# A change to a kernel

A Trainium2 kernel in raw Bass. Each change is traced through the code before it is run; then its result is given, and at the end why.

## The inputs

From the reference program:

~~~python
D_MODEL = 2048
BATCH = 1
SEQ = 256
DEPTH = 1
CTX_LEN = 256
GRID_W = 64
CHUNK = 128
EPS = 1e-6
ADA_CHUNKS = 6
R_HEADS = 8
R_DK = 64
R_DV = 128
R_QK = R_HEADS * R_DK
R_WIDTH = R_HEADS * R_DV
ROPE_BASE = 10000.0
M_HEADS = 4
M_DK = 128
M_DV = 256
M_QK = M_HEADS * M_DK
M_WIDTH = M_HEADS * M_DV
M_CONV = 3
M_N_GATES = 2 * 2 * M_HEADS
P_HEADS = 8
P_NKEYS = 128
P_EXPERTS = P_NKEYS * P_NKEYS
P_DQ = 256
P_TOPK = 16
P_BLOCK = 128
IN_SPLITS = (R_QK, R_QK, R_WIDTH, R_WIDTH, M_QK, M_QK, M_WIDTH, M_WIDTH, M_N_GATES, D_MODEL, D_MODEL)
IN_COLS = 2 * R_QK + 2 * R_WIDTH + 2 * M_QK + 2 * M_WIDTH + M_N_GATES + 2 * D_MODEL
N_MEM = 256
NEG = -1e30
POOL_WINDOWS = (2, 4, 8, 16)
POOL_GROUPS = 4
POOL_GW = D_MODEL // 8
POOL_W = POOL_GROUPS * POOL_GW
SWA_CONFIGS = ((128, 1), (512, 4), (2048, 16))
SWA_GROUPS = 3
SWA_HPG = 4
SWA_HEADS = SWA_GROUPS * SWA_HPG
HEAD_DIM = 128
SWA_QKV = SWA_HEADS * HEAD_DIM
SWA_OUT = SWA_HPG * HEAD_DIM
BLK = 128
GLA_HEADS = 4
def setup_inputs(seed=0):
    out = dict(first_inputs(seed))
    for name, value in second_inputs(seed + 1).items():
        if name != "x":
            out[name + "_2"] = value
    return out
def setup_inputs(seed=0):
    import zlib
    import numpy as np
    out = dict(_drawn_inputs(seed))
    spreads = {}
    factors = {}
    for name, (base, spread) in spreads.items():
        noise = np.random.default_rng([zlib.crc32(name.encode()), seed]).standard_normal(out[name].shape)
        drawn = base * np.exp(spread * noise) if base else spread * noise
        out[name] = jnp.asarray(drawn.astype(out[name].dtype))
    for name, factor in factors.items():
        out[name] = (out[name] * factor).astype(out[name].dtype)
    return out
~~~

## The kernel

This version passes the check below. Parts that the changes do not touch are left out, as marked.

~~~python
from contextlib import ExitStack
import numpy as np
import concourse.bass as bass
from concourse import mybir
F32 = mybir.dt.float32
F32R = mybir.dt.float32r
U32 = mybir.dt.uint32
ALU = mybir.AluOpType
ACT = mybir.ActivationFunctionType
AX = mybir.AxisListType.X
ds = bass.ds
P = 128
T = 256
TB = T // P
# ... lines 15 to 20 left out
R_HEADS, R_DK, R_DV = 8, 64, 128
M_HEADS, M_DK, M_DV = 4, 128, 256
RQ, RK, RV, RG, MQ, MK, MV, MO, MG = 0, 512, 1024, 2048, 3072, 3584, 4096, 5120, 6144
# ... lines 24 to 46 left out
        self.eng, self.sem, self.n, self.moved = eng, sem, 0, 0
# ... lines 48 to 60 left out
    def sem(name):
        held.append(nc.alloc_semaphore(name=name))
        return held[-1]
    return sem
def shape_constants():
# ... lines 66 to 70 left out
    n_ax = R_DK // 4
# ... lines 72 to 74 left out
    rope = np.stack([np.cos(ang), np.sin(ang)], axis=1).reshape(T, -1)
# ... lines 76 to 99 left out
    return {
        "k_ident": np.eye(P, dtype=f), "k_rope": split(rope), "k_rel": split(rel), "k_pos": split(pos),
# ... lines 102 to 145 left out
def phase_opening(nc, e):
    ring, ps, io = e.ring, e.ps, e.io
    with ExitStack() as ctx:
        sem = phase_semaphores(nc, ctx)
        sb = lambda name, shape, dt=F32: ctx.enter_context(nc.sbuf_tensor(name, shape, dt))
        tb_done, cols_out, gates_in, gates_done = sem("tb_done"), sem("cols_out"), sem("gates_in"), sem("gates_done")
        split = e.split
        w_gate = e.lat[:, 0, 0:KB * N_GATES].rearrange("p (k n) -> p k n", n=N_GATES)
# ... lines 154 to 159 left out
        raw, xn = e.cxt[:, :, 0:D], e.lat[:, 1, 0:TB * D].rearrange("p (b d) -> p b d", b=TB)
# ... lines 161 to 170 left out
        stage_rows = e.lat[:, 0, 2 * CG:4 * CG].rearrange("p (h n) -> p h n", h=2)
# ... lines 172 to 189 left out
        bias_of = lambda s, a: e.cols_a[:, a * KB + s * STAGE_K:a * KB + (s + 1) * STAGE_K].rearrange("p (q i) -> p q i", q=2).unsqueeze(3).to_broadcast([P, 2, TILE_K, 2])
# ... lines 191 to 214 left out
        cond_acc = (e.lat[:, 0, LAT_COLS - CG:LAT_COLS], e.lat[:, 1, LAT_COLS - CG:LAT_COLS], e.lat[:, 1, 0:CG], sb("cond_acc", [P, CG])[:])
        ROWS_EACH = ADA2 // SUM_GROUPS
        pick = sb("cond_pick", [P, ROWS_EACH + SUM_M])
        cond_bias, cond_rows = e.lat[:, 0, RG:RG + CG], e.lat[:, 1, RG:RG + CG]
        group_rows = lambda j: slice(SUM_M * j, SUM_M * j + ROWS_EACH)
        bias_zero = sem("cond_bias_zero")
        gate_rows, gates_out, gates_turned = e.lat[0:2 * N_GATES, 0, 0:2 * T], sem("gates_out"), sem("gates_turned")
# ... lines 222 to 271 left out
        def _(act):
# ... lines 273 to 289 left out
            for f in range(PAIRS):
                act.wait_ge(x_turned, f + 1)
                act.activation(e.hT[:, 2 * f:2 * f + 2].rearrange("p k t -> p (k t)"), ps[:, 4 + f % 2], ACT.Copy).then_inc(x_out, 1)
# ... lines 293 to 310 left out
            def columns(c):
# ... lines 312 to 317 left out
                for j in range(width[c]):
# ... lines 319 to 322 left out
                    cols, at = (e.lat[:, j], first) if j < TB else (e.cxt[:, j - TB], at_context)
# ... lines 324 to 328 left out
                    act.activation(dst, src, ACT.Copy).then_inc(cols_out, 1)
# ... lines 330 to 338 left out
            for m in range(TILES):
# ... lines 340 to 343 left out
                if m == 2 * SLOTS:
                    act.wait_ge(gates_in, 16)
                    act.activation(w_gate_hi, w_gate, ACT.Copy).then_inc(gate_hi_ready, 1)
# ... lines 347 to 472 left out
        def _(dve):
# ... lines 474 to 524 left out
            for s in range(STAGES):
# ... lines 526 to 531 left out
                dve.scalar_tensor_tensor(e.scale1[:, here], e.ada[:, KB + s * STAGE_K:KB + (s + 1) * STAGE_K], 1.0,
                                         e.cols_a[:, 96 + s * STAGE_K:96 + (s + 1) * STAGE_K].unsqueeze(2).to_broadcast([P, STAGE_K, 2]),
# ... lines 534 to 568 left out
            step(dve.tensor_tensor(e.gates[:], both[:, :, 0], e.gate_bias[:].unsqueeze(1).to_broadcast([P, 4, N_GATES]), ALU.add))
# ... lines 570 to 583 left out
class WeightSplit:
# ... lines 585 to 592 left out
    def write_hi(self, act, ring, piece, m, halves=(0, 1)):
        slot, turn = piece
        ring.arrived(act, slot, turn)
        for h in halves:
            act.wait_ge(self.free, m * 2 + (h + 1))
            act.activation(self.hi[:, self.place(slot, h)], ring.tile[:, slot, h * self.HALF:(h + 1) * self.HALF], ACT.Copy).then_inc(self.hi_ready, 1)
# ... lines 599 to 646 left out
def phase_first_block(nc, e):
    ring, ps, io, lat, cxt = e.ring, e.ps, e.io, e.lat, e.cxt
    with ExitStack() as ctx:
        sem = phase_semaphores(nc, ctx)
        sb = lambda name, shape, dt=F32: ctx.enter_context(nc.sbuf_tensor(name, shape, dt))
        mix_at = next_place(nc)
        mix = sb("mixer_space", [P, 9216])
        y_split_at = nc.alloc_sbuf_tensor_at("y_split", [P, 2, KB, TB, P], F32R, offset=mix_at)
        split, M0 = e.split, e.split_tiles
        base, w_in = ring.turn, io["w_in"][0]
        G_COLS = ((GR, GR + CG, GR + 2 * CG), (GR + 3 * CG, GM, GM + CG, GM + 2 * CG, GM + 3 * CG))
        COLS = G_COLS[0] + (RG, RG + CG, MO, MO + CG) + G_COLS[1]
        N_COLS, N_OUT = len(COLS), D // CG
        N = N_COLS + 2 * N_OUT
        Y0, W0 = N_COLS, N_COLS + N_OUT
        SLOTS_ALL = N * SLOTS
        gate_r = lambda n: cxt[:, :, n * CG:(n + 1) * CG] if n < 3 else lat[:, :, RQ:RQ + CG]
        col_at = lambda c: MO_LAT + c - MO if MO <= c < MG else c
        gate_m = lambda n: lat[:, :, (RK, MQ, MK, RV)[n]:(RK, MQ, MK, RV)[n] + CG]
        cols_at = [gate_r(0), gate_r(1), gate_r(2)] + [lat[:, :, col_at(c):col_at(c) + CG] for c in COLS[3:7]] + [gate_r(3)] + [gate_m(n) for n in range(N_OUT)]
        cols_fn = [ACT.Sigmoid] * 3 + [ACT.Silu] * 2 + [ACT.Sigmoid] * 7
        GROUPS = N_COLS + 3 * N_OUT
        def group_of(m):
            c, t = divmod(m, SLOTS)
            if c < Y0:
                return c, t, SLOTS
            if c < W0:
                return Y0 + 2 * (c - Y0) + t // 2, t % 2, 2
# ... lines 675 to 681 stand in the diff
        dti = mix[:, 4096:5120].rearrange("p (i s t) -> p i s t", i=2, t=T)
        att = mix[:, 5120:6144].rearrange("p (i s t) -> p i s t", i=2, t=T)
        state = mix[:, 6144:7168].rearrange("p (h e) -> p h e", e=R_DV)
# ... lines 685 to 691 stand in the diff
        by_head = lambda ap, h: ap.rearrange("p b (h e) -> p b h e", h=h)
        sq_of = lambda ap, h: ap.rearrange("p (b h e) -> p b h e", b=TB, h=h)
        J, R, H = 2 * TB, 2 * M_HEADS, M_HEADS
        ew = mix[:, 0:2048].rearrange("p (i j t) -> p i j t", i=2, t=T)
        M = mix[0:R, 2048:2560].rearrange("p (d t) -> p d t", d=2)
        urow, pick = mix[0:R, 2560:3072], mix[0:R, 3072:4096].rearrange("p (r c) -> p r c", c=P)
        causal = mix[:, 4096:5120].rearrange("p (s c) -> p s c", s=TB)
        qT, kT = mix[:, 5120:6144].rearrange("p (h t) -> p h t", t=T), mix[:, 6144:8192].rearrange("p (h t) -> p h t", t=2 * T)
        mz, mu, mw, lf, gsum, us = (mix[:, 8480 + 32 * i:8512 + 32 * i].rearrange("p (j r) -> p j r", j=J) for i in range(6))
        em, den = mix[:, 8672:8688].rearrange("p (b r) -> p b r", b=TB), mix[:, 8688:8692].rearrange("p (b c) -> p b c", b=TB)
        m_stat, mctx = mix[:, 8692:8700].rearrange("p (b h) -> p b h", b=TB), mix[0:R, 8700:8701]
        ltri = mix[:, 8704:9088].rearrange("p (c n) -> p c n", n=P)
        mem_y, m_sq = lat[:, :, RV:RV + 1024], mix[:, 0:2048]
        hs = lambda tb, h: mem_y[:, tb, h * M_DV:(h + 1) * M_DV]
        seq = ((2, 3, 0, 1), (3, 2, 1, 0))
        convs = [(lat, MQ + h * P, h, qT[:, h]) for h in range(H)]
        convs += [(lat, MK + h * P, H + h, kT[:, h, 0:T]) for h in range(H)]
        convs += [(cxt, 1536 + h * P, H + h, kT[:, h, T:2 * T]) for h in range(H)]
        PER_SLOT = 3
        values = lambda j, h: (lat[:, j, MV + h * V_STRIDE:MV + (h + 1) * V_STRIDE] if j < TB else
                               cxt[:, j - TB, 2048 + h * V_STRIDE:2048 + (h + 1) * V_STRIDE])
        value_ones = [cols[:, :, at:at + H * V_STRIDE].rearrange("p b (h e) -> p b h e", e=V_STRIDE)[:, :, :, M_DV] for cols, at in ((lat, MV), (cxt, 2048))]
        max_rows = ps[:, 6:8, V_STRIDE:V_STRIDE + P]
        y_hi, y_lo = y_split_at[:, 0], y_split_at[:, 1]
        y_cols = lambda k: (RG if k < KB // 2 else MO_LAT - KB // 2 * P) + k * P
        m_hi = lambda k: e.hT_hi[:, k].rearrange("p (b t) -> p b t", b=TB)
        m_lo = lambda k: e.lat_split[:, :, y_cols(k):y_cols(k) + P]
        gt1 = lambda n: cxt[:, n, 1536:2048] if n < 2 else lat[:, n - 2, RV + CG:RV + 2 * CG]
        x_again = lambda n: lat[:, :, MV + n * CG:MV + (n + 1) * CG] if n < 2 else cxt[:, :, 2048 + (n - 2) * CG:2048 + (n - 1) * CG]
        prod = mix[:, 8192:9216].rearrange("p (b c) -> p b c", b=TB)
        h2 = e.h2 = nc.alloc_sbuf_tensor_at("h2_tokens", [P, TB, D], F32, offset=mix_at)
        e.h2_at = mix_at
        early_keys, early_shift = (lambda j: cxt[:, j, 0:HP // 2 * P]), (lambda j: lat[:, j, RK:RK + D // 2])
        scale2 = lambda n: lat[:, n // 2, MQ + n % 2 * CG:MQ + (n % 2 + 1) * CG]
        g2 = lambda n: cxt[:, n, 2 * CG:3 * CG] if n < 2 else lat[:, n - 2, RQ:RQ + CG]
# ... lines 727 to 729 left out
        HEAD_AT = [STATE_AT + 3 + h for h in range(R_HEADS)]
# ... lines 731 to 736 left out
        M_GATED = M_NORM + 3
        Y_AT = M_GATED + 1
        columns_at = lambda g: SLOTS * (g + 1) + (3 if g == 0 else 0)
        assert R_GATED[1] < columns_at(7) and Y_AT + FILLS // 2 < SLOTS * Y0
        turn_bank = (X, Y, X, Y, V, U, X, Y)
        m_fill_at = lambda f: SLOTS * (Y0 + f // 2 + 1) + 1
        fill_bank = lambda f: 4 + f % 4
        tables, m_tables, ltri_in, late_in = sem("ret_tables"), sem("m_tables"), sem("ltri_in"), sem("late_in")
        cols_out, out_done = sem("block_cols_out"), sem("block_out_done")
        ls_sems = tuple(sem(f"ls_{n}") for n in ("neg_abs", "exp", "one_plus", "ln"))
        expo_ready, dec_ready, rot_ready, kdec_ready, qdec_ready = sem("expo_ready"), sem("dec_ready"), sem("rot_ready"), sem("kdec_ready"), sem("qdec_ready")
        state_done, state_out, turn_done, turn_out = sem("state_done"), sem("state_out"), sem("turn_done"), sem("turn_out")
        dlog_ready, dexp_ready, att_done, att_ready = sem("dlog_ready"), sem("dexp_ready"), sem("att_done"), sem("att_ready")
        y_done, y_out = sem("ret_y_done"), sem("ret_y_out")
        centred, squared, var_ready, root_ready, normed = sem("hn_centred"), sem("hn_squared"), sem("hn_var"), sem("hn_root"), sem("hn_normed")
        conv_in, conv_ready, silu_out = sem("conv_in"), sem("conv_ready"), sem("silu_out")
        lf_ready, sums_done, u_ready, u_turned = sem("lf_ready"), sem("sums_done"), sem("u_ready"), sem("u_turned")
        max_ready, max_turned, m_ready, em_ready = sem("max_ready"), sem("max_turned"), sem("m_ready"), sem("em_ready")
        ones_ready = sem("value_ones")
        mrow_done, gap_ready, exp_ready = sem("mrow_done"), sem("gap_ready"), sem("exp_ready")
# ... lines 757 to 763 stand in the diff
                return turn_of(w_in[:, COLS[c]:COLS[c] + CG], slice(0, CG))
            if c < W0:
                cols = slice((c - Y0) * CG, (c - Y0 + 1) * CG)
                return [k_tile(io[w][0], s, cols) for w in ("w_ret_out", "w_mlstm_out") for s in range(2)]
            if c < N:
                return turn_of(io["w_out"][0], slice((c - W0) * CG, (c - W0 + 1) * CG))
            return turn_of(io["peer_query"][0], slice(0, CG))
        @block.sync
        def _(sp):
            sp.dma_start(rz, io["ret_decay"][0].rearrange("a h -> (a h)").partition_broadcast(P)).then_inc(tables, 16)
            sp.dma_start(rope, io["k_rope"]).then_inc(tables, 16)
            sp.dma_start(pos, io["k_pos"]).then_inc(tables, 16)
            sp.dma_start(rel, io["k_rel"]).then_inc(tables, 16)
            sp.dma_start(ltri, io["k_ltri"]).then_inc(ltri_in, 16)
            sp.dma_start(e.iota16[:], io["k_iota16"]).then_inc(early_in, 16)
            for c in range(1, N + 1):
                load_tiles(sp, ring, sources(c), base + c)
                if c == (R_NORM + SLOTS) // SLOTS:
                    sp.wait_ge(y_done, R_HEADS)
                    sp.dma_start(pick, io["k_pick"]).then_inc(m_tables, 16)
# ... lines 784 to 789 left out
                if c == W0 + 1:
                    sp.wait_ge(m_turned, FILLS)
                    for n in range(N_OUT):
                        cols = slice(n * CG, (n + 1) * CG)
                        sp.dma_start(scale2(n), e.mod_rows[0, 2 * D:3 * D][cols].partition_broadcast(P)).then_inc(early_in, 16)
                        sp.dma_start(g2(n), io["norm2_g"][0, cols].partition_broadcast(P)).then_inc(early_in, 16)
                    for j in range(2):
                        sp.dma_start(early_keys(j), io["peer_keys"][0].rearrange("h a k d -> k (h a) d")[:, j * HP // 2:(j + 1) * HP // 2]).then_inc(early_in, 16)
                        sp.dma_start(early_shift(j), e.mod_rows[0, D + j * D // 2:D + (j + 1) * D // 2].partition_broadcast(P)).then_inc(early_in, 16)
# ... lines 799 to 803 left out
        def _(pe):
# ... lines 805 to 811 left out
            def dense(m):
# ... lines 813 to 816 left out
                if c == W0:
                    pe.wait_ge(m_lo_out, 2 * (t + 1))
                for h, tb in ((0, 0), (1, 0)) if m >= SLOTS_ALL - LATE else ((0, 0), (0, 1), (1, 0), (1, 1)):
                    at = split.place(t, h)
                    if tb == 0 and h == 0:
                        pe.wait_ge(split.first_ready, M0 + m + 1)
                    elif tb == 0:
                        pe.wait_ge(ring.used, (base + c) * SLOTS + t + 1)
                    if first == 0 and h == 0 and g >= 2:
                        if g - 2 < N_COLS:
                            pe.wait_ge(cols_out, (g - 2) * TB + tb + 1)
                        else:
                            pe.wait_ge(out_done, (g - 2 - N_COLS) * TB + tb + 1)
                    for kk in range(split.HALF):
                        k = t * TILE_K + h * split.HALF + kk
                        hi, lo = lhs(m, k, tb)
                        out, w_hi, w_lo = ps[:, 2 * (g % 2) + tb], split.hi[:, at, kk], split.lo[:, at, kk]
                        begin, end = first == 0 and h == 0 and kk == 0, first == count - 1 and h == 1 and kk == split.HALF - 1
                        pe.matmul(out, hi, w_hi, start=begin, stop=False, skip_group_check=True)
                        pe.matmul(out, hi, w_lo, start=False, stop=False, skip_group_check=True)
                        mm = pe.matmul(out, lo, w_hi, start=False, stop=end, skip_group_check=True)
# ... lines 838 to 843 stand in the diff
                        mm = pe.matmul(ps[:, V + h // 4, (h % 4) * P:(h % 4 + 1) * P], kdec[:, tb, h].rearrange("p a n -> p (a n)"),
                                       cxt[:, tb, 512 + h * R_DV:512 + (h + 1) * R_DV], start=(tb == 0), stop=(tb == TB - 1))
                mm.then_inc(state_done, 1)
            def turn_qk(f):
                if f == 0:
                    pe.wait_ge(rot_ready, 1)
                if f == 4:
                    pe.wait_ge(qdec_ready, 2)
                    pe.wait_ge(state_out, 1)
                if f in (2, 3):
                    pe.wait_ge(turn_out, f - 1)
                if f in (6, 7):
                    pe.wait_ge(turn_out, f - 3)
                for a in range(2):
                    for tb in range(TB):
                        j = 2 * (f % 4) + a
                        src = rotated[:, tb, j * P:(j + 1) * P] if f < 4 else lat[:, tb, MO_LAT + j * P:MO_LAT + (j + 1) * P]
                        tr = pe.transpose(ps[:, turn_bank[f], a * T + tb * P:a * T + (tb + 1) * P], src, e.ident[:])
                tr.then_inc(turn_done, 1)
            def ret_scores(h):
                lo, pair = (h % 2) * R_DK, h // 2
# ... lines 865 to 868 left out
                for s in range(TB):
                    mm = pe.matmul(ps[:, X + h % 2, s * T:(s + 1) * T], turned[lo:lo + R_DK, 2 + pair // 2, pair % 2, s * P:(s + 1) * P],
                                   turned[lo:lo + R_DK, pair // 2, pair % 2, :], start=True, stop=True)
                mm.then_inc(att_done, 1)
            def ret_out(h):
# ... lines 874 to 876 left out
                for tb in range(TB):
                    out = ps[:, V + h % 2, tb * P:(tb + 1) * P]
                    for s in range(TB):
                        pe.matmul(out, att[:, h % 2, s, tb * P:(tb + 1) * P], lat[:, s, RV + h * R_DV:RV + (h + 1) * R_DV],
# ... lines 881 to 883 left out
            def gate_sums():
                pe.wait_ge(ltri_in, 16)
                pe.wait_ge(lf_ready, 1)
                pe.wait_ge(y_out, R_HEADS - 1)
                for d in range(2):
                    for at, j in enumerate(seq[d]):
                        out = ps[:, V, j * R + d * H:j * R + (d + 1) * H]
# ... lines 891 to 894 left out
            def turn_u():
                pe.wait_ge(u_ready, 1)
                pe.wait_ge(y_out, R_HEADS)
                for j in range(J):
                    tr = pe.transpose(ps[0:R, U, j * P:(j + 1) * P], us[:, j], e.ident[:])
                tr.then_inc(u_turned, 1)
            def turn_max():
                pe.wait_ge(max_ready, 1)
                for d in range(2):
                    for tb in range(TB):
                        at = 64 + (d * TB + tb) * R
                        tr = pe.transpose(ps[:, V, at:at + R], M[:, d, tb * P:(tb + 1) * P], e.ident[0:R, 0:R])
                tr.then_inc(max_turned, 1)
            def conv_turn(i):
                if i == 0:
                    pe.wait_ge(att_ready, R_HEADS)
# ... lines 911 to 913 left out
                for tb in range(TB):
                    at = i % PER_SLOT % 2 * T + tb * P
                    tr = pe.transpose(ps[:, X + i % PER_SLOT // 2, at:at + P], src[:, tb, col:col + P], e.ident[:])
# ... lines 917 to 927 left out
            def scores(h):
# ... lines 929 to 932 left out
                for j in range(J):
                    mm = pe.matmul(ps[:, X + j // 2, (j % 2) * T:(j % 2 + 1) * T], kT[:, h, j * P:(j + 1) * P], qT[:, h], start=True, stop=True)
                mm.then_inc(qk_done, 1)
            def numerator(n):
# ... lines 937 to 943 left out
                for tb in range(TB):
                    blocks = [j for j in range(J) if j >= TB or j == tb or (j > tb) == (d == 1)]
                    for i, j in enumerate(blocks):
                        begin, end = i == 0, i == len(blocks) - 1
                        weight = ew[:, n % 2, j, tb * P:(tb + 1) * P]
                        mm = pe.matmul(ps[:, V + tb, 0:V_STRIDE], weight, values(j, h), start=begin, stop=end, skip_group_check=True)
                mm.then_inc(num_done, 1)
            def turn_y(f):
# ... lines 952 to 955 left out
                for a in range(2):
                    for tb in range(TB):
                        k = 2 * f + a
                        tr = pe.transpose(ps[:, fill_bank(f), a * T + tb * P:a * T + (tb + 1) * P], lat[:, tb, y_cols(k):y_cols(k) + P], e.ident[:])
# ... lines 960 to 969 left out
            for m in range(SLOTS_ALL):
# ... lines 971 to 975 left out
                for h in range(R_HEADS):
                    if m == HEAD_AT[h] + 1:
                        ret_out(h)
                for h in range(R_HEADS):
# ... lines 980 to 1006 left out
        def _(act):
# ... lines 1008 to 1021 left out
                act.wait_ge(centred, use)
                act.activation(sq, y, ACT.Square).then_inc(squared, 1)
            def root(use, stat):
                act.wait_ge(var_ready, use)
                act.activation(stat, stat, ACT.Sqrt).then_inc(root_ready, 1)
            def copy_hi(f, turned_sem, at, out_sem):
                act.wait_ge(turned_sem, f + 1)
                for a in range(2):
                    x = act.activation(at(2 * f + a), ps[:, fill_bank(f), a * T:(a + 1) * T].rearrange("p (b t) -> p b t", b=TB), ACT.Copy)
                x.then_inc(out_sem, 1)
            def token_squares(n):
                if n == 0:
                    act.wait_ge(m_lo_out, FILLS)
                for tb in range(TB):
                    act.wait_ge(out_done, (2 * N_OUT + n) * TB + tb + 1)
                    act.activation(ps[:, 4 + tb], e.x[:, tb, n * CG:(n + 1) * CG], ACT.Square, accum_out=e.ss2[:, tb, n:n + 1])
            for m in range(SLOTS_ALL):
                if m + 1 < SLOTS_ALL:
                    split.write_hi(act, ring, ((m + 1) % SLOTS, base + (m + 1) // SLOTS), M0 + m + 1)
                for g in range(N_COLS):
                    if m == columns_at(g):
# ... lines 1043 to 1048 stand in the diff
                for f in range(8):
                    if m == TURN_AT[f]:
                        act.wait_ge(turn_done, f + 1)
                        act.activation(turned[:, f].rearrange("p a t -> p (a t)"), ps[:, turn_bank[f]], ACT.Copy,
                                       scale=R_DK ** -0.5 if f in (2, 3) else 1.0).then_inc(turn_out, 1)
                if m == STATE_AT + 1:
                    act.wait_ge(state_done, 1)
                    act.activation(state, ps[:, V:V + 2].rearrange("p b (h e) -> p (b h) e", e=R_DV), ACT.Copy).then_inc(state_out, 1)
                for h in range(R_HEADS):
                    if m == HEAD_AT[h] + 1:
                        act.wait_ge(y_done, h + 1)
                        act.activation(ret_y[:, :, h * R_DV:(h + 1) * R_DV], ps[:, V + h % 2, 0:T].rearrange("p (b e) -> p b e", b=TB),
                                       ACT.Copy).then_inc(y_out, 1)
                for h in range(R_HEADS):
                    if m == HEAD_AT[h] - 1:
                        act.wait_ge(dlog_ready, h + 1)
                        act.activation(dti[:, h % 2], dti[:, h % 2], ACT.Exp).then_inc(dexp_ready, 1)
                if m == LF_AT:
                    log_sigmoid_on_scalar(act, ls_sems, 2, mu, mw, lf)
                if m == R_NORM:
                    square(1, by_head(ret_y, R_HEADS), sq_of(r_sq, R_HEADS))
# ... lines 1070 to 1076 left out
                    act.wait_ge(m_ready, 1)
                    act.activation(em, em, ACT.Exp).then_inc(em_ready, 1)
                for n in range(R):
                    if m == T0 + n:
                        act.wait_ge(gap_ready, n + 1)
                        act.activation(ew[:, n % 2], ew[:, n % 2], ACT.Exp, scale=-1.0).then_inc(exp_ready, 1)
                if m == M_NORM:
                    square(2, by_head(mem_y, M_HEADS), sq_of(m_sq, M_HEADS))
                if m == M_NORM + 1:
                    root(2, m_stat)
                for f in range(FILLS):
                    if m == Y_AT + f // 2:
                        copy_hi(f, y_turned, lambda k: y_hi[:, k], y_hi_out)
                    if m == m_fill_at(f):
                        copy_hi(f, m_turned, m_hi, m_hi_out)
                for n in range(N_OUT - 1):
                    if m == tiles_at_end[Y0 + 2 * N_OUT + n] + 1:
                        token_squares(n)
            act.activation(ps[:, 6, 0:1], e.ident[:, 0:1], ACT.Sqrt)
        @block.vector
        def _(dve):
# ... lines 1098 to 1105 stand in the diff
                step(dve.tensor_tensor(o[:, :, :, 1], t2, cos, ALU.mult))
                step(dve.tensor_tensor(rotary_tmp, t1, sin, ALU.mult))
                dve.tensor_tensor(o[:, :, :, 1], o[:, :, :, 1], rotary_tmp, ALU.add).then_inc(rot_ready, 1)
            def decayed_keys():
                dve.wait_ge(dec_ready, 1)
                for d in range(2):
                    dve.scalar_tensor_tensor(kdec[:, :, :, d], cxt[:, :, 0:R_HEADS * R_DK].rearrange("p b (h n) -> p b h n", h=R_HEADS),
                                             R_DK ** -0.5, dec[:, d].unsqueeze(3).to_broadcast([P, TB, R_HEADS, R_DK]),
                                             ALU.mult, ALU.mult).then_inc(kdec_ready, 1)
            def decayed_queries():
                dve.wait_ge(rot_ready, 1)
                for d in range(2):
                    dve.tensor_tensor(qdec[:, :, :, d], rotated[:, :, 0:R_HEADS * R_DK].rearrange("p b (h n) -> p b h n", h=R_HEADS),
                                      dec[:, 2 + d].unsqueeze(3).to_broadcast([P, TB, R_HEADS, R_DK]), ALU.mult).then_inc(qdec_ready, 1)
            def decay_logs(h):
                if h == 0:
                    dve.wait_ge(state_done, 1)
                if h >= 2:
                    dve.wait_ge(att_ready, h - 1)
                step(dve.tensor_scalar(dti[:, h % 2], rel[:, :, 0:T], lg[:, h:h + 1], None, ALU.mult))
                dve.scalar_tensor_tensor(dti[:, h % 2], rel[:, :, T:2 * T], lg[:, R_HEADS + h:R_HEADS + h + 1], dti[:, h % 2],
                                         ALU.mult, ALU.add).then_inc(dlog_ready, 1)
            def weigh_ret(h):
# ... lines 1129 to 1137 left out
                dve.tensor_tensor(att[:, h % 2], ps[:, X + h % 2].rearrange("p (s t) -> p s t", s=TB), dti[:, h % 2],
                                  ALU.mult).then_inc(att_ready, 1)
            def centre(y, stat, width):
                step(dve.tensor_reduce(stat, y, AX, ALU.add))
                step(dve.tensor_scalar(stat, stat, 1.0 / width, None, ALU.mult))
                dve.tensor_tensor(y, y, stat.unsqueeze(3).to_broadcast(list(y.shape)), ALU.subtract).then_inc(centred, 1)
# ... lines 1144 to 1147 left out
            def normalise(use, y, stat):
                dve.wait_ge(root_ready, use)
                step(dve.reciprocal(stat, stat))
                step(dve.tensor_tensor(y, y, stat.unsqueeze(3).to_broadcast(list(y.shape)), ALU.mult))
# ... lines 1152 to 1157 left out
            def gate_sums():
# ... lines 1159 to 1161 left out
                step(dve.tensor_copy(gsum, ps[:, V, 0:J * R].rearrange("p (j r) -> p j r", j=J)))
                dve.tensor_tensor(by_dir(us), gates[:, :, :, 0], by_dir(gsum), ALU.subtract).then_inc(u_ready, 1)
            def running_max():
                dve.wait_ge(u_turned, 1)
                dve.wait_ge(y_done, R_HEADS)
                step(dve.tensor_copy(urow, ps[0:R, U]))
# ... lines 1168 to 1172 left out
            def floors():
                dve.wait_ge(max_turned, 1)
                for d in range(2):
                    for tb in range(TB):
                        at = (d * TB + tb) * R + d * H
                        step(dve.tensor_tensor(em[:, tb, d * H:(d + 1) * H], gsum[:, tb, d * H:(d + 1) * H], ps[:, V, 64 + at:64 + at + H], ALU.add))
                dve.tensor_scalar(em, em, -1.0, 85.0, ALU.mult, ALU.min).then_inc(m_ready, 1)
            def conv(i):
                _, _, r, dst = convs[i]
                dve.wait_ge(conv_in, (i // PER_SLOT + 1) * PER_SLOT)
                if i == 0:
                    dve.wait_ge(y_done, R_HEADS)
                at = i % PER_SLOT % 2 * T
                x = ps[:, X + i % PER_SLOT // 2, at:at + T]
# ... lines 1187 to 1199 left out
            def weigh(n):
# ... lines 1201 to 1207 left out
                dve.scalar_tensor_tensor(flat, ps[:, X:X + 2].rearrange("p b n -> p (b n)"), M_DK ** -0.5, flat, ALU.mult, ALU.mult).then_inc(weighed, 1)
            def divide(n):
# ... lines 1210 to 1213 left out
                raw = ps[:, V:V + TB, M_DV]
# ... lines 1215 to 1217 left out
                for tb in range(TB):
                    num, rec, out = ps[:, V + tb, 0:M_DV], den[:, 1, tb:tb + 1], hs(tb, h)
# ... lines 1220 to 1252 left out
            def scales():
                dve.wait_ge(early_in, 13 * 16)
# ... lines 1255 to 1258 left out
            dve.wait_ge(tables, 64)
            log_sigmoid_on_vector(dve, step, ls_sems, 1, rz, ru, rw, lg)
            wide = [P, 2, TB, R_HEADS]
            for d in range(2):
                x = dve.tensor_tensor(dec.rearrange("p (k d) b h -> p d k b h", d=2)[:, d],
                                      lg[:, d * R_HEADS:(d + 1) * R_HEADS].unsqueeze(1).unsqueeze(1).to_broadcast(wide),
                                      pos[:, :, 0:4].rearrange("p b (k d) -> p d k b", d=2)[:, d].unsqueeze(3).to_broadcast(wide), ALU.mult)
# ... lines 1266 to 1269 left out
            for m in range(SLOTS_ALL):
                for h in range(R_HEADS):
                    if m == HEAD_AT[h]:
                        weigh_ret(h)
                for h in range(R_HEADS):
# ... lines 1275 to 1287 left out
                if m == R_NORM:
                    dve.wait_ge(y_out, R_HEADS)
                    centre(by_head(ret_y, R_HEADS), r_stat, R_DV)
                if m == R_NORM + 1:
                    variance(1, sq_of(r_sq, R_HEADS), r_stat, R_DV)
                if m == R_NORM + 2:
                    normalise(1, by_head(ret_y, R_HEADS), r_stat)
                for i in range(2):
                    if m == R_GATED[i]:
                        dve.wait_ge(cols_out, (3 + i + 1) * TB)
                        gate = lat[:, :, RG + i * CG:RG + (i + 1) * CG]
# ... lines 1299 to 1315 left out
                if m == M_GATED:
                    dve.wait_ge(cols_out, 7 * TB)
                    dve.wait_ge(normed, 2)
                    gate = lat[:, :, MO_LAT:MO_LAT + 2 * CG]
# ... lines 1320 to 1367 left out
def phase_peer(nc, e):
    ring, ps, io, TOP = e.ring, e.ps, e.io, PEER_TOP
    with ExitStack() as ctx:
        sem = phase_semaphores(nc, ctx)
        sb = lambda name, shape, dt=F32: ctx.enter_context(nc.sbuf_tensor(name, shape, dt))
# ... lines 1373 to 1416 left out
        shift2 = lambda f: e.lat[:, f // 2, RK + f % 2 * CG:RK + (f % 2 + 1) * CG]
# ... lines 1418 to 1465 left out
        def _(sp):
# ... lines 1467 to 1481 left out
            for i, src in enumerate((io["final_g"], e.mod_rows[0, 3 * D:4 * D], io["g_pre_2"][0])):
                sp.dma_start(row(i), src.unsqueeze(0)).then_inc(rows_in, 16)
# ... lines 1484 to 1530 left out
        def _(pe):
# ... lines 1532 to 1640 left out
            for G in range(GROUPS):
# ... lines 1642 to 1686 left out
                for i in range(3):
                    if G == ROW_AT[i]:
# ... lines 1689 to 1693 left out
                        for b in range(FILLS_X):
                            mm = pe.matmul(ps[:, b], e.ident[32 * i:32 * i + 1, 32 * i:32 * i + 1].to_broadcast([1, P]), part(row(i), b), start=True, stop=True)
# ... lines 1696 to 1710 left out
        def _(act):
            step = e.act_step
            def copy_query(u):
# ... lines 1714 to 1721 left out
                act.activation(qT[:, u % 2, cols], ps[:, u % 2, cols], ACT.Copy).then_inc(q_out, 1)
            def copy_score(u):
# ... lines 1724 to 1726 left out
                act.activation(scores[:, i].rearrange("p b k -> p (b k)")[:, cols], ps[:, 2 + u % 2, cols], ACT.Copy).then_inc(s_out, 1)
            def copy_keys(n, f):
                act.wait_ge(turned, n + 1)
                act.activation(keysT[:, 4 * f:4 * f + 4].rearrange("p a k -> p (a k)"), ps[:, 4 + n % 2], ACT.Copy).then_inc(turned_out, 1)
            def copy_h2(n, tb, g):
                act.wait_ge(turned, n + 1)
                act.activation(e.hT[:, 4 * g:4 * g + 4, tb * P:(tb + 1) * P], ps[:, 4 + n % 2].rearrange("p (a t) -> p a t", a=4),
                               ACT.Copy).then_inc(turned_out, 1)
# ... lines 1735 to 1738 left out
            def copy_hi(tb, f):
# ... lines 1740 to 1742 left out
                if tb == 0 and f < EARLY:
                    act.activation(e.hT[:, 4 * f:4 * f + 4, P:2 * P], turned_xn, ACT.Copy).then_inc(full_out, 1)
                act.activation(e.hT_hi[:, 4 * f:4 * f + 4, tb * P:(tb + 1) * P], turned_xn, ACT.Copy).then_inc(hi_out, 1)
# ... lines 1746 to 1767 left out
            for G in range(GROUPS):
# ... lines 1769 to 1777 left out
                act.activation(share[:, first:first + 1], gelu[:, first:first + 1], ACT.Copy, scale=weight[:, first:first + 1]).then_inc(share_ready, 1)
                if G == GROUPS - 1:
                    act.wait_ge(share_ready, G + 1)
                    act.activation(diag[:, 2], e.ident[:], ACT.Copy, scale=share[:, first:first + 1]).then_inc(diag_ready, 1)
                    act.wait_ge(dot_done, first + 2)
                    step(act.activation(gelu[:, first + 1:first + 2], dots[:, first + 1:first + 2], ACT.Gelu))
                step(act.activation(share[:, first + 1:first + 2], gelu[:, first + 1:first + 2], ACT.Copy, scale=weight[:, first + 1:first + 2]))
                if G >= 2:
                    act.wait_ge(odd_added, G - 1)
                act.activation(diag[:, G % 2], e.ident[:], ACT.Copy, scale=share[:, first + 1:first + 2]).then_inc(diag_ready, 1)
# ... lines 1788 to 1797 left out
                for i in range(3):
                    if G == ROW_AT[i]:
# ... lines 1800 to 1802 left out
                        act.activation(spread[i], square_out, ACT.Copy).then_inc(rows_out, 1)
# ... lines 1804 to 1822 left out
                if 0 <= G - MEM_SCALE < TB:
                    j = G - MEM_SCALE
                    act.wait_ge(mem_inverse, 1)
                    act.activation(mem[j], mem[j], ACT.Copy, scale=mem_rstd[:, j:j + 1]).then_inc(mem_normed, 1)
                if 0 <= G - (MEM_TURN + 1) < KB // 2:
                    f = G - (MEM_TURN + 1)
                    act.wait_ge(mem_turned, f + 1)
                    act.activation(memT[:, 2 * f], ps[:, f % 2, 0:T], ACT.Copy, scale=e.cols_b[:, 72 + 2 * f:73 + 2 * f])
                    act.activation(memT[:, 2 * f + 1], ps[:, f % 2, T:2 * T], ACT.Copy, scale=e.cols_b[:, 73 + 2 * f:74 + 2 * f]).then_inc(mem_turned_out, 1)
                for n in range(N_KV):
                    if G == KV + (n + 1) * SLOTS * TB + 1:
                        act.wait_ge(kv_tb_done, n + 1)
                        act.wait_ge(ring.used, used_after((N + n + 1) * SLOTS, base))
                        for tb in range(TB):
                            act.activation(e.kv[:, tb, n * CG:(n + 1) * CG], ps[:, 2 * n + tb], ACT.Copy).then_inc(kv_out, 1)
# ... lines 1838 to 1858 left out
        def _(dve):
# ... lines 1860 to 1867 left out
            def pair_list(r):
                wide = [P, TOP, TOP]
                step(dve.tensor_tensor(pairs[:], top_now[:, 0].unsqueeze(2).to_broadcast(wide), top_now[:, 1].unsqueeze(1).to_broadcast(wide), ALU.add))
                top16(dve, step, pairs[:].rearrange("p i j -> p (i j)"), left[:], best, best_at)
                dve.tensor_tensor(weight[:, r * R_PICKS:(r + 1) * R_PICKS], best[:], best[:, 0:1].to_broadcast([P, TOP]), ALU.subtract).then_inc(shifted, 1)
# ... lines 1873 to 1881 left out
            def first_pick_numbers():
# ... lines 1883 to 1885 left out
                step(dve.tensor_tensor(sums.rearrange("p (i j) -> p i j", j=FIRST), top_now[:, 0, few].unsqueeze(2).to_broadcast(wide),
                                       top_now[:, 1, few].unsqueeze(1).to_broadcast(wide), ALU.add))
# ... lines 1888 to 1892 left out
                for a in range(2):
                    step(dve.tensor_tensor(ones, iota16[:, few].unsqueeze(1).to_broadcast(wide), half_f[:, a, few].unsqueeze(2).to_broadcast(wide), ALU.is_equal))
                    step(dve.tensor_tensor(ones, ones, top_key[:, a, few].unsqueeze(1).to_broadcast(wide), ALU.mult))
# ... lines 1896 to 1898 left out
            def pick_numbers(r):
# ... lines 1900 to 1904 left out
                for a in range(2):
                    step(dve.tensor_tensor(hot[:], iota16[:].unsqueeze(1).to_broadcast(wide), half_f[:, a].unsqueeze(2).to_broadcast(wide), ALU.is_equal))
                    step(dve.tensor_tensor(hot[:], hot[:], top_key[:, a].unsqueeze(1).to_broadcast(wide), ALU.mult))
# ... lines 1908 to 2045 left out
def phase_second_projection(nc, e):
    ring, ps, io, p2 = e.ring, e.ps, e.io, e.p2
    with ExitStack() as ctx:
        sem = phase_semaphores(nc, ctx)
        sb = lambda name, shape, dt=F32: ctx.enter_context(nc.sbuf_tensor(name, shape, dt))
# ... lines 2051 to 2097 left out
        tables, lr_in, gla_in, pool_in = sem("dist_in"), sem("lr_in"), sem("gla_tables"), sem("pool_tables")
# ... lines 2099 to 2113 left out
        def _(sp):
            def load_dist(g):
                sp.dma_start(dist[:], io["k_dist"][:, :, g * T:(g + 1) * T]).then_inc(tables, 16)
# ... lines 2117 to 2146 left out
        def _(pe):
            X, Y, V, U = 4, 5, 6, 7
# ... lines 2149 to 2178 left out
            def turn_qk(n):
# ... lines 2180 to 2182 left out
                for b in range(TB):
                    pe.transpose(ps[:, X, b * P:(b + 1) * P], p2[:, b, q_at(n):q_at(n) + P], e.ident[:])
                for b in range(TB):
                    tr = pe.transpose(ps[:, X, T + b * P:T + (b + 1) * P], key(n, b), e.ident[:])
# ... lines 2187 to 2195 left out
            def turn_ex(n):
                pe.wait_ge(exp_ready, TB * (n + 1))
                for b in range(TB):
                    for tb in range(b if n < NSWA else 0, TB):
                        tr = pe.transpose(ps[:, X, b * T + tb * P:b * T + (tb + 1) * P], sc[:, tb, b * P:(b + 1) * P], e.ident[:])
                tr.then_inc(ex_turned, 1)
            def low_rank():
                pe.wait_ge(lr_lo_ready, 1)
                for k in range(KB):
                    hi, lo = e.hT_hi[:, k], e.hT_lo[:, :, k]
                    pe.matmul(ps[0:16, V, 0:T], w_lr_hi[:, k], hi, start=(k == 0), stop=False)
                    pe.matmul(ps[0:16, V, 0:T], w_lr_lo[:, k], hi, start=False, stop=False)
                    mm = pe.matmul(ps[0:16, V, 0:T], w_lr_hi[:, k], lo, start=False, stop=(k == KB - 1))
                mm.then_inc(lr_done, 1)
            def decay_logits(h):
# ... lines 2211 to 2214 left out
                pe.matmul(ps[:, V, 0:T], w_alpha[:, h * P:(h + 1) * P], e.lrT[:], start=True, stop=True).then_inc(z_done, 1)
            def gla_turn(h):
# ... lines 2217 to 2220 left out
                for a, first in enumerate((CQ, CK)):
                    for tb in range(TB):
                        tr = pe.transpose(ps[:, V, a * T + tb * P:a * T + (tb + 1) * P], p2[:, tb, first + h * P:first + (h + 1) * P], e.ident[:])
                tr.then_inc(gla_turned, 1)
            def gla_scores(h):
# ... lines 2226 to 2228 left out
                for tb in range(TB):
                    tr = pe.transpose(ps[:, U, tb * P:(tb + 1) * P], rest(h)[:, tb * P:(tb + 1) * P], e.ident[:])
                tr.then_inc(kd_turned, 1)
                for tb in range(TB):
                    mm = pe.matmul(ps[:, V, tb * P:(tb + 1) * P], grow(h)[:, tb * P:(tb + 1) * P], shrink(h)[:, tb * P:(tb + 1) * P], start=True, stop=True)
                mm.then_inc(a_done, 1)
            def gla_states(h):
# ... lines 2236 to 2238 left out
                for c in range(NC - 1):
                    lo, out = (c % 2) * C, ps[:, V, DV:2 * DV] if c == 1 else ps[:, U, c // 2 * DV:(c // 2 + 1) * DV]
                    mm = pe.matmul(out, kd_tok(h)[lo:lo + C, c // 2], gla_v(h)[lo:lo + C, c // 2], start=True, stop=True)
                mm.then_inc(kv_done, 1)
            def gla_out(h):
                pe.wait_ge(state_ready, (NC - 1) * (h + 1))
                pe.wait_ge(pad_ready, h + 1)
                for tb in range(TB):
                    out = ps[:, U, tb * DV:(tb + 1) * DV]
# ... lines 2248 to 2252 left out
            def pool_mean(g):
# ... lines 2254 to 2258 left out
                for cb in range(2):
                    at = A_VAL + (2 * g + cb) * P
                    for tb in range(TB):
                        mm = pe.matmul(ps[:, X, cb * T:(cb + 1) * T], p2[:, tb, at:at + P], windows(g, tb), start=(tb == 0), stop=(tb == TB - 1))
# ... lines 2263 to 2305 left out
        def _(act):
            X, Y, U = 4, 5, 7
            def copy_out(n):
                act.wait_ge(o_done, n + 1)
                act.activation(p2[:, :, q_at(n):q_at(n) + P], ps[:, Y, 0:T].rearrange("p (b c) -> p b c", b=TB), ACT.Copy).then_inc(o_out, 1)
            def copy_qk(n):
# ... lines 2312 to 2314 left out
                act.activation(qk[:, 0:T], ps[:, X, 0:T], ACT.Copy, scale=SCALE)
                act.activation(qk[:, T:2 * T], ps[:, X, T:2 * T], ACT.Copy).then_inc(qk_out, 1)
# ... lines 2317 to 2321 left out
            def copy_ex(n):
# ... lines 2323 to 2325 left out
                if n < NSWA:
                    act.activation(exT[:, 0], ps[:, X, 0:T], ACT.Copy)
                    act.activation(exT[:, 1, P:T], ps[:, X, T + P:2 * T], ACT.Copy).then_inc(ex_out, 1)
                else:
                    act.activation(exT[:].rearrange("p s t -> p (s t)"), ps[:, X], ACT.Copy).then_inc(ex_out, 1)
# ... lines 2331 to 2338 left out
            for m in range(SLOTS_ALL):
                if m + 1 > EARLY:
                    split.write_hi(act, ring, ((m + 1) % SLOTS, base + (m + 1) // SLOTS), m + 1)
                if m == 2 * SLOTS + 1:
                    act.wait_ge(lr_in, 16)
                    act.activation(w_lr_hi, w_lr, ACT.Copy).then_inc(lr_hi_ready, 1)
# ... lines 2345 to 2362 left out
                for h in range(H):
# ... lines 2364 to 2374 left out
                    if m == GLA_AT[h] + 1:
                        act.wait_ge(kd_turned, h + 1)
                        act.activation(kd_tok(h), ps[:, U, 0:T].rearrange("p (b n) -> p b n", b=TB), ACT.Copy).then_inc(kd_out, 1)
                    if m == GLA_AT[h] + 3:
                        act.wait_ge(gla_o_done, h + 1)
                        act.activation(gla_v(h), ps[:, U].rearrange("p (b e) -> p b e", b=TB), ACT.Copy)
                        for tb in range(TB):
                            if h + tb:
                                act.wait_ge(gla_squared, TB * h + tb)
                            act.activation(junk, ps[:, U, tb * DV:(tb + 1) * DV], ACT.Square, accum_out=stat[:, h, tb:tb + 1]).then_inc(gla_squared, 1)
# ... lines 2385 to 2389 left out
                for g in range(G):
                    if m == POOL_AT[g]:
# ... lines 2392 to 2395 left out
                        act.activation(pooled_T[:], ps[:, X], ACT.Copy).then_inc(pooled_out, 1)
        @block.vector
        def _(dve):
            step = e.dve_step
            Y, V, U = 5, 6, 7
# ... lines 2401 to 2408 left out
            def scale_scores(n):
# ... lines 2410 to 2412 left out
                if n < NSWA:
                    dve.wait_ge(tables, 16 * (n // PER + 1))
# ... lines 2415 to 2453 left out
            for m in range(SLOTS_ALL):
# ... lines 2455 to 2478 left out
                if m == LR_AT:
                    dve.wait_ge(lr_done, 1)
                    dve.tensor_copy(e.lrT[:], ps[0:16, V, 0:T]).then_inc(lr_out, 1)
                for h in range(H):
                    if m == Z_AT[h]:
# ... lines 2484 to 2486 left out
                        step(dve.tensor_scalar(z, ps[:, V, 0:T], e.cols_b[:, 88 + h:89 + h], None, ALU.add))
# ... lines 2488 to 2491 left out
                    if m == Z_AT[h] + 2:
# ... lines 2493 to 2500 left out
                        last = by_chunk(u)[:, :, C - 1:C].to_broadcast([P, NC, C])
                        dve.tensor_tensor(by_chunk(rest(h)), last, by_chunk(u), ALU.subtract).then_inc(rest_ready, 1)
                    if m == GLA_AT[h]:
                        dve.wait_ge(gla_turned, h + 1)
                        dve.wait_ge(exps, 3 * H)
                        q, k = ps[:, V, 0:T], ps[:, V, T:2 * T]
                        if h >= 1:
                            dve.wait_ge(gla_o_done, h)
                        step(dve.tensor_copy(decay[:].unsqueeze(2), by_chunk(shrink(h))[:, :, C - 1:C]))
# ... lines 2510 to 2515 left out
                    if m == GLA_AT[h] + 1:
                        dve.wait_ge(a_done, h + 1)
                        both = lambda j: clip[:, j].unsqueeze(1).to_broadcast([P, TB, P])
                        step(dve.tensor_tensor(aT(h), ps[:, V, 0:T].rearrange("p (b n) -> p b n", b=TB), both(0), ALU.min))
                        dve.tensor_tensor(aT(h), aT(h), both(1), ALU.max).then_inc(a_ready, 1)
                    if m == GLA_AT[h] + 2:
                        dve.wait_ge(kv_done, h + 1)
                        for c in range(NC - 1):
                            kv = ps[:, V, DV:2 * DV] if c == 1 else ps[:, U, c // 2 * DV:(c // 2 + 1) * DV]
# ... lines 2525 to 2542 left out
                for g in range(G):
                    if m == POOL_AT[g] + 1:
                        dve.wait_ge(mix_done, g + 1)
                        dve.tensor_tensor(p2[:, :, A_VAL + g * W:A_VAL + (g + 1) * W], ps[:, Y].rearrange("p (b n) -> p b n", b=TB),
                                          pool_scale(g).unsqueeze(1).to_broadcast([P, TB, W]), ALU.mult).then_inc(mixed_ready, 1)
# ... lines 2548 to 2559 left out
def phase_second_merge(nc, e):
    ring, ps, io, p2 = e.ring, e.ps, e.io, e.p2
    with ExitStack() as ctx:
        sem = phase_semaphores(nc, ctx)
        sb = lambda name, shape: ctx.enter_context(nc.sbuf_tensor(name, shape, F32))
# ... lines 2565 to 2701 left out
        def _(act):
            def copy_hi(fill):
                act.wait_ge(turned, fill + 1)
                act.activation(hi_of(fill), bank_blocks(e, 6 + fill % 2), ACT.Copy).then_inc(hi_out, 1)
# ... lines 2706 to 2810 left out
def build(nc, io, out):
    with ExitStack() as ctx:
        sb = lambda name, shape, dt=F32: ctx.enter_context(nc.sbuf_tensor(name, shape, dt))
        rounded = lambda name, shape, at: nc.alloc_sbuf_tensor_at(name, shape, F32R, offset=at)
        sem = lambda name: ctx.enter_context(nc.semaphore(name))
        e = Shared()
        e.io, e.out = io, out
        e.ps = ctx.enter_context(nc.psum_tensor("banks", [P, 8, CG], F32))
# ... lines 2819 to 2830 left out
        e.dve_step = Steps(nc.vector, sem("dve_steps"))
# ... lines 2832 to 2839 left out
        with ExitStack() as block1:
            sb1 = lambda name, shape: block1.enter_context(nc.sbuf_tensor(name, shape, F32))
            lat_at = next_place(nc)
            e.lat = sb1("lat_cols", [P, TB, LAT_COLS])
# ... lines 2844 to 2847 left out
            with ExitStack() as proj:
# ... lines 2849 to 2852 left out
                e.chT_lo, e.ch_sum = ([t[:, tb, at:at + T] for tb, at in late] for t in (e.lat_split, e.lat))
# ... lines 2854 to 2882 left out
~~~

## The check

Each version is built for the chip and then run in the instruction-level simulator with its race detector on. The run must end, and the outputs must be finite and agree with the reference within bounds. A version can fail by a data race, a semaphore race, a deadlock, NaN or inf, wrong values, a read of memory that it has not written, or a refusal by the build. The simulator fills memory that was never written with NaN and refuses most reads of bytes that still belong to an earlier tile.

## Change 1, to the kernel above

~~~diff
--- before.py
+++ after.py
@@ -675,7 +675,7 @@
             return Y0 + 2 * N_OUT + c - W0, t, SLOTS
         tiles_at_end = {group_of(m)[0]: m + 1 for m in range(SLOTS_ALL)}
         X, Y, V, U = 4, 5, 6, 7
-        rotated, rotary_tmp = lat[:, :, RG:RG + 1024], mix[:, 0:1024].rearrange("p (b g n) -> p b g n", b=TB, n=32)
+        rotated, rotary_tmp = lat[:, :, RG:RG + 1024], ps[:, X:X + 2].rearrange("p k n -> p (k n)").rearrange("p (b g n) -> p b g n", b=TB, n=32)
         qdec = lat[:, :, MO_LAT:MO_LAT + 1024].rearrange("p b (h a n) -> p b h a n", a=2, n=R_DK)
         turned = mix[:, 0:4096].rearrange("p (f a t) -> p f a t", a=2, t=T)
         kdec = mix[:, 4096:6144].rearrange("p (b h a n) -> p b h a n", b=TB, h=R_HEADS, a=2)
@@ -685,7 +685,7 @@
         rel = mix[:, 7168:8192].rearrange("p (s c) -> p s c", s=TB)
         rope = mix[:, 8192:8320].rearrange("p (b c) -> p b c", b=TB)
         pos = mix[:, 8320:8328].rearrange("p (b c) -> p b c", b=TB)
-        dec = mix[:, 8328:8392].rearrange("p (c b h) -> p c b h", b=TB, h=R_HEADS)
+        rope_bank, dec = ps[:, V, 0:2 * R_DK].rearrange("p (b c) -> p b c", b=TB), ps[:, V, 2 * R_DK:3 * R_DK].rearrange("p (c b h) -> p c b h", b=TB, h=R_HEADS)
         rz, ru, rw, lg = (mix[:, 8392 + 16 * i:8408 + 16 * i] for i in range(4))
         r_stat, r_sq = mix[:, 8456:8472].rearrange("p (b h) -> p b h", b=TB), mix[:, 0:2048]
         ret_y = lat[:, :, RQ:RQ + 1024]
@@ -757,7 +757,7 @@
         qk_done, weighed, num_done, h_ready = sem("qk_done"), sem("weighed"), sem("num_done"), sem("h_ready")
         y_ready, y_turned, y_hi_out, y_lo_out = sem("y_ready"), sem("y_turned"), sem("y_hi_out"), sem("y_lo_out")
         merged, m_turned, m_hi_out, m_lo_out = sem("merged"), sem("m_turned"), sem("m_hi_out"), sem("m_lo_out")
-        early_in = sem("early_in")
+        early_in, rope_out = sem("early_in"), sem("rope_out")
         block = ctx.enter_context(nc.Block())
         def sources(c):
             if c < Y0:
@@ -838,6 +838,7 @@
                     if tb == TB - 1:
                         mm.then_inc(split.free, 1)
             def states():
+                pe.wait_ge(qdec_ready, 2)
                 pe.wait_ge(kdec_ready, 2)
                 for h in range(R_HEADS):
                     for tb in range(TB):
@@ -1043,6 +1044,8 @@
                         columns(g)
                 if m == 0:
                     log_sigmoid_on_scalar(act, ls_sems, 1, ru, rw, lg)
+                    act.wait_ge(tables, 64)
+                    act.activation(rope_bank, rope, ACT.Copy).then_inc(rope_out, 1)
                 if m == 2:
                     act.wait_ge(expo_ready, 1)
                     act.activation(dec, dec, ACT.Exp).then_inc(dec_ready, 1)
@@ -1098,8 +1101,9 @@
             step = e.dve_step
             def rotary():
                 v = lat[:, :, RQ:RQ + 2 * R_HEADS * R_DK].rearrange("p b (h a n) -> p b h a n", a=2, n=32)
-                cos, sin = (rope[:, :, c:c + 32].unsqueeze(2).to_broadcast([P, TB, 2 * R_HEADS, 32]) for c in (0, 32))
+                cos, sin = (rope_bank[:, :, c:c + 32].unsqueeze(2).to_broadcast([P, TB, 2 * R_HEADS, 32]) for c in (0, 32))
                 t1, t2, o = v[:, :, :, 0], v[:, :, :, 1], rotated.rearrange("p b (g a n) -> p b g a n", a=2, n=32)
+                dve.wait_ge(rope_out, 1)
                 step(dve.tensor_tensor(o[:, :, :, 0], t1, cos, ALU.mult))
                 step(dve.tensor_tensor(rotary_tmp, t2, sin, ALU.mult))
                 step(dve.tensor_tensor(o[:, :, :, 0], o[:, :, :, 0], rotary_tmp, ALU.subtract))
~~~

### Trace

1. The hunks in order.
- `rotary_tmp` moves from `mix[:, 0:1024]` to PSUM banks X and Y (4 and 5).
- New `rope_bank` is `ps[:, V, 0:128]`; `dec` moves from `mix[:, 8328:8392]` to `ps[:, V, 128:192]`; V is bank 6.
- New semaphore `rope_out`.
- `states` on TensorE gains `pe.wait_ge(qdec_ready, 2)`.
- ScalarE at `m == 0` waits `tables` 64, copies `rope` to `rope_bank`, increments `rope_out`.
- `rotary` takes `cos` and `sin` from `rope_bank` and waits `rope_out` 1.

2. Shapes. `ps` is `[P, 8, CG]` fp32, and `ps[:, X + h % 2, s * T:(s + 1) * T]` with s up to 1 needs 512 columns, a full 2 KiB bank. Two banks give 1024 columns, b=2, g=16, n=32, equal to the old `mix[:, 0:1024]`. `rope_bank` has 128 columns, [P, 2, 64], as `mix[:, 8192:8320]` has. `dec` has 64 columns, [P, 4, 2, 8]. The ranges 0:128 and 128:192 are disjoint.

3. Operand legality in `rotary`. The Trainium skill, "PSUM — Partial Sum Buffer", allows a VectorE instruction at most one tensor input from PSUM. `t1`, `t2` and `o` lie in `lat` (SBUF).
- `(t1, cos)`, `(t2, sin)`, `(t2, cos)`, `(t1, sin)`: one PSUM input each.
- `(o, rotary_tmp)` twice: one PSUM input.
The outputs into `rotary_tmp` are fp32, a 4-byte write. The `dec` product reads `lg` and `pos` from `mix`. `decayed_keys` reads `cxt` and `dec`, `decayed_queries` reads `rotated` and `dec`. Every printed operand is legal.

4. First write of `rope_bank`. Four DMAs (`rz`, `rope`, `pos`, `rel`) add 16 each to `tables`, so 64 means all landed. The copy then raises `rope_out` from 0 to 1, its only increment, and `rotary` waits for 1 before its first read. No cycle arises: `tables` needs only the first four DMAs of the sync queue. Read after write is closed.

5. TensorE overwriting bank 6. `states` writes `ps[:, V + h // 4, (h % 4) * P:...]`: h=0 covers 0:128 (`rope_bank`), h=1 covers 128:256 (`dec`), h=7 is bank 7. `kdec_ready` 2 covers both `dec` reads of `decayed_keys`; the new `qdec_ready` 2 covers both of `decayed_queries`, which itself waits `rot_ready` 1, raised by the last `rotary` instruction after its `step` chain. The ScalarE accesses precede through `rope_out` and `dec_ready`. These hazards are ordered.

6. TensorE overwriting banks 4 and 5. `turn_bank` is X, Y, X, Y, V, U, X, Y. f=0 waits `rot_ready` 1 before writing X, and f=1 to 7 follow on the same queue. The instruction that raises `rot_ready` is the last reader of `rotary_tmp`. `dense` writes `2 * (g % 2) + tb`, banks 0 to 3 only. `rotary_tmp` is safe here.

7. ScalarE copy against the VectorE write of `dec`, both in bank 6 on all 128 partitions. The same page of the Trainium skill states that two engines in one bank and quadrant collide even on disjoint columns. ScalarE runs `log_sigmoid_on_scalar(act, ls_sems, 1, ru, rw, lg)`, the `tables` wait, then the copy. VectorE runs `dve.wait_ge(tables, 64)`, `log_sigmoid_on_vector(...)`, then the two `tensor_tensor` writes into `dec`. Is there an edge between the copy and those writes? The copy's only signal is `rope_out`, and its only waiter is inside `rotary`. No wait on it stands between `log_sigmoid_on_vector` and the `for d in range(2)` loop. The `ls_sems` handshake ends, on the ScalarE side, before the copy is issued, so it cannot report the copy's completion. In the other direction the copy waits only on `tables`; `expo_ready` is waited at `m == 2`, after it. The call of `rotary` is in lines left out. If it follows the `dec` loop, nothing orders a ScalarE write to columns 0:128 against a VectorE write to columns 128:192, and both are released by the end of the same handshake.

8. The other placement. Suppose `rotary` were reached through a printed call before the `dec` loop: the printed lines 1258 to 1265 contain none, so the first case is the one the code supports. A second pair remains as well. `act.activation(dec, dec, ACT.Exp)` at `m == 2` reads and writes bank 6 after `expo_ready` 1 alone, while `rotary` reads `cos` and `sin` from bank 6 after `rope_out` 1 alone. `dec_ready` is waited in `decayed_keys`, not in `rotary`, and ScalarE has no printed wait on `rot_ready`. Unless the unprinted call order places `decayed_keys` first, or raises `expo_ready` after `rotary`, this pair is unordered too.

9. Weighing. Shapes, operands, semaphore counts and every TensorE overwrite close. No bytes are shared without order, but bank 6 is touched by ScalarE and VectorE with no semaphore between them: first the `rope_bank` copy against the `dec` writes (step 7), which no schedule orders, then possibly the Exp against `rotary` (step 8). The forecast is a data race reported as a PSUM bank conflict on bank 6, provided the detector guards by bank.

Verdict before the run: it fails with a data race (chance of passing: 30 in 100).

### Result

The version failed with a data race.

~~~text
PsumBankConflict: PSUM bank conflict (core 0): DVE WRITE(banks) and the earlier Activation WRITE(banks) both use PSUM bank 6, partitions 0-31, and nothing orders them: the earlier instruction is Activation instruction #182 and engine DVE is only synchronized with Activation instructions through #181.
Prior Instruction I-6769 : ACT Activation wait:S[ret_tables]>=64 out=[dt.float32@banks_set+3072:[[4096, 128], [1, 128]]] in=[dt.float32@mixer_space_set+8192:[[9216, 128], [1, 128]], 0, 1, 0] func=ActivationFunctionType.Copy  update:S[rope_out]++1
Current Instruction I-7388 : DVE TensorTensor wait:S[dve_steps]>=142 out=[dt.float32@banks_set+3200:[[4096, 128], [32, 2], [1, 16]]] in=[dt.float32@mixer_space_set+8440:[[9216, 128], [0, 2], [0, 2], [1, 8]], dt.float32@mixer_space_set+8320:[[9216, 128], [2, 2], [4, 2], [0, 8]]] op=AluOpType.mult 
~~~

## Trying a fix

Step 7 found it: Activation #182, the copy into `rope_bank` (+3072), and DVE I-7388, a `dec` product (+3200), write bank 6, while DVE knows Activation only through #181. A repair must separate them and step 8's Exp/`rotary` pair; moving `rope_bank` to U does both without extra waits.

~~~diff
--- before.py
+++ after.py
@@ -686,5 +686,5 @@
         rope = mix[:, 8192:8320].rearrange("p (b c) -> p b c", b=TB)
         pos = mix[:, 8320:8328].rearrange("p (b c) -> p b c", b=TB)
-        rope_bank, dec = ps[:, V, 0:2 * R_DK].rearrange("p (b c) -> p b c", b=TB), ps[:, V, 2 * R_DK:3 * R_DK].rearrange("p (c b h) -> p c b h", b=TB, h=R_HEADS)
+        rope_bank, dec = ps[:, U, 0:2 * R_DK].rearrange("p (b c) -> p b c", b=TB), ps[:, V, 2 * R_DK:3 * R_DK].rearrange("p (c b h) -> p c b h", b=TB, h=R_HEADS)
         rz, ru, rw, lg = (mix[:, 8392 + 16 * i:8408 + 16 * i] for i in range(4))
         r_stat, r_sq = mix[:, 8456:8472].rearrange("p (b h) -> p b h", b=TB), mix[:, 0:2048]
~~~

The copy and the `rotary` reads now use bank 7, ordered by `rope_out`; the `dec` writes and Exp keep bank 6. `states` reaches bank 7 from h=4, after `qdec_ready` 2 and therefore after `rotary`. No count changes and no wait is added. The remaining risks are an unprinted early user of bank 7, and a deadlock at the wait in `states` if the left-out calls place `decayed_queries` after a wait on `state_done`. Passing is more likely than not. Chance of passing: 77 in 100.

The patched version passed the check.

The run confirms that with `rope_bank` in bank 7 nothing in the check fails, and neither the feared early user of bank 7 nor the deadlock in `states` shows; the patched version was not run on a chip. The patch cures the fault by separating the banks, adds no wait and keeps the table in PSUM. It gives up only the packing of both tensors into one bank. Whether step 8's pair was really unordered stays untested.

## Why change 1 failed

The deciding rule comes from the Trainium skill, "PSUM — Partial Sum Buffer": two engines on one bank and quadrant collide even on different columns, so guarding goes by bank and quadrant, not by address. In the passing kernel `dec` lay in `mix`, in SBUF, and no ScalarE copy of `rope` existed.

A chip would be harmed (not run): when the two writes overlap in time, that page reports a `PSUM_COLLISION` error and mostly dropped writes.

The trace in hindsight. Step 7 decided it. One detail is false: step 8 counts line 1258 as printed, but the listing leaves it out, and the printed lines there are 1259 to 1265.

Steps 7 and 8 rested on left-out lines: the call order of `rotary` and the body of `log_sigmoid_on_scalar`. The message settles that no wait on `rope_out` precedes the `dec` write, and that the detector guards by bank, the proviso of step 9.

The second pair of step 8, the Exp on `dec` against the `cos`/`sin` reads, was not reached. The patched version lacks it, as the two tensors sit in banks 6 and 7.

To carry over. When a change moves SBUF scratch into PSUM, list every ScalarE, VectorE and TensorE access per bank and 32-partition quadrant, not per column range, and find an ordering between each two accesses by different engines. Two small tensors packed into the same bank and quadrant and read or written by different engines need an ordering, or separate banks or quadrants.
